# A change to a kernel

A Trainium2 kernel in raw Bass. Each change is traced through the code before it is run; then its result is given, and at the end why.

## The inputs

From the reference program:

~~~python
D_MODEL = 1024
BATCH = 1
SEQ = 256
DEPTH = 1
DEC_BATCH = 8
DEC_SEQ = 1
PAST_LEN = 2048
PAGE_SIZE = 128
MIX_W = D_MODEL
CONV_W = MIX_W // 2
CONV_GROUPS = 4
CONV_K = 3
RET_W = MIX_W // 2
RET_HEADS = 4
RET_HD = RET_W // RET_HEADS
RET_CHUNK = 128
ROPE_BASE = 10000.0
PROJ_W = 3 * CONV_W + 4 * RET_W
N_EXPERTS = 32
TOP_K = 4
D_FF = D_MODEL
SWIGLU_LIMIT = 7.0
SWIGLU_ALPHA = 1.702
EXPERT_BLOCK = 128
RMS_EPS = 1e-6
GN_EPS = 1e-5
kernel_name = "hymba_conv_retention_moe_step"
_drawn_inputs = setup_inputs
def setup_inputs(seed: int = 0) -> dict:
    key = jax.random.key(seed)
    ks = jax.random.split(key, 20)
    f32 = jnp.float32
    nrm = lambda k, s, sc: jax.random.normal(k, s, f32) * sc
    return {
        "x_prompt": nrm(ks[0], (BATCH, SEQ, D_MODEL), 1.0),
        "x_sample": nrm(ks[1], (DEC_BATCH, DEC_SEQ, D_MODEL), 1.0),
        "state_conv": nrm(ks[2], (DEPTH, DEC_BATCH, CONV_K - 1, CONV_W), 1.0),
        "state_ret": nrm(ks[3], (DEPTH, DEC_BATCH, RET_HEADS, RET_HD, RET_HD), 0.5),
        "norm_mix": 1.0 + nrm(ks[4], (DEPTH, D_MODEL), 0.02),
        "w_in": nrm(ks[5], (DEPTH, D_MODEL, PROJ_W), D_MODEL ** -0.5),
        "conv_w": nrm(ks[6], (DEPTH, CONV_K, CONV_W), CONV_K ** -0.5),
        "ret_norm": 1.0 + nrm(ks[7], (DEPTH, RET_W), 0.02),
        "w_out": nrm(ks[8], (DEPTH, MIX_W, D_MODEL), MIX_W ** -0.5),
        "norm_ffn": 1.0 + nrm(ks[9], (DEPTH, D_MODEL), 0.02),
        "w_router": nrm(ks[10], (DEPTH, D_MODEL, N_EXPERTS), D_MODEL ** -0.5),
        "b_router": nrm(ks[11], (DEPTH, N_EXPERTS), 0.01),
        "w_up": nrm(ks[12], (DEPTH, N_EXPERTS, D_MODEL, 2 * D_FF), D_MODEL ** -0.5),
        "b_up": nrm(ks[13], (DEPTH, N_EXPERTS, 2 * D_FF), 0.01),
        "w_down": nrm(ks[14], (DEPTH, N_EXPERTS, D_FF, D_MODEL), D_FF ** -0.5),
        "b_down": nrm(ks[15], (DEPTH, N_EXPERTS, D_MODEL), 0.01),
        "norm_final": 1.0 + nrm(ks[16], (D_MODEL,), 0.02),
    }
def setup_inputs(seed=0):
    import zlib
    import numpy as np
    out = dict(_drawn_inputs(seed))
    spreads = {}
    factors = {'ret_norm': 4.154, 'b_router': 2.799, 'b_up': 8.0, 'b_down': 22.117, 'norm_final': 8.176}
    for name, (base, spread) in spreads.items():
        noise = np.random.default_rng([zlib.crc32(name.encode()), seed]).standard_normal(out[name].shape)
        drawn = base * np.exp(spread * noise) if base else spread * noise
        out[name] = __import__('jax').numpy.asarray(drawn.astype(out[name].dtype))
    for name, factor in factors.items():
        out[name] = (out[name] * factor).astype(out[name].dtype)
    return out
~~~

## The kernel

This version passes the check below. Parts that the changes do not touch are left out, as marked.

~~~python
from contextlib import ExitStack
import concourse.bass as bass
from concourse import mybir
F32 = mybir.dt.float32
BF16 = mybir.dt.bfloat16
I32 = mybir.dt.int32
U32 = mybir.dt.uint32
ALU = mybir.AluOpType
ACT = mybir.ActivationFunctionType
AX = mybir.AxisListType
P = 128
D = 1024
SEQ = 256
NS = 8
T = SEQ + NS
CT = 3
CONV_W = 512
HEADS = 4
HD = 128
CHUNK = 128
PROJ = 7 * 512
E = 32
TOP = 4
FF = 1024
KT = D // P
CAP = 64
# ... lines 27 to 31 left out
W = 256
# ... lines 33 to 40 left out
TOK = [(0, 128), (128, 128), (256, NS)]
# ... lines 42 to 44 left out
def hybrid_layer(nc, x_prompt, x_sample, state_conv, state_ret, norm_mix, w_in, conv_w, ret_norm, w_out,
# ... lines 46 to 54 left out
    with ExitStack() as top:
        def make(ctx):
            def sb(name, shape, dt=F32):
                return ctx.enter_context(nc.sbuf_tensor(name, shape, dt))
            return sb
        def sem(name):
            return top.enter_context(nc.semaphore(name))
        sb = make(top)
        ring_all = sb("ring_all", [P, RING, 4 * FF])
        ring_a, ring_b = ring_all[:, 0:FIRST, :], ring_all[:, FIRST:RING, :]
        ident = sb("ident", [P, P])
        slots = sb("slots", [P, P])
        minus_half = sb("minus_half", [P, 1])
        x_tok = sb("x_tok", [P, CT, D])
        h_tok = sb("h_tok", [P, CT, D])
        vec = sb("vec", [P, 112])
        pick = sb("pick", [P, 2, CAP])
        shared = sb("shared", [P, HEADS * (SEQ + 2)])
        pick_b = sb("pick_b", [P, CT, CAP], BF16)
        xn_s = sb("xn_s", [P, D], BF16)
        rankm = sb("rankm", [P, CT, E])
        gates = sb("gates", [P, CT, E])
        bias_up = sb("bias_up", [P, E, 2, KT])
# ... lines 78 to 83 stand in the diff
        bank = top.enter_context(nc.psum_tensor("bank", [P, 8, 512], F32))
        xn1 = shared[:, 0:D]
        xn2, rest2 = h_tok[32:32 + NS, 2, :], h_tok[64:64 + NS, 2, :]
        PIECE2 = (32, 64, 0)
        xn_p = x_tok[:].rearrange("p c d -> p (c d)").bitcast(BF16).rearrange("p (c a d) -> p c a d", c=2, a=3)
        def piece(c, a):
            return xn_p[:, c, a, :] if c < 2 else xn_s[PIECE2[a]:PIECE2[a] + NS, :]
        landed = [sem(f"landed{s}") for s in range(RING)]
        slots_in = sem("slots_in")
        pick_in = sem("pick_in")
        pick_ready = sem("pick_ready")
        first_piece = sem("first_piece")
# ... lines 96 to 103 left out
        place = {chunk: s for s, chunk in enumerate(stream)}
# ... lines 105 to 114 left out
        def last_src(p, c):
            return w_down[0, E - 1, :, p * 512:(p + 1) * 512].rearrange("(q k) n -> q k n", k=KT)[:, 4 * c:4 * c + 4]
# ... lines 117 to 124 left out
        with ExitStack() as ph:
# ... lines 126 to 133 left out
            w_ring = ring_b[:, 2, :].rearrange("p (s k w) -> p s k w", s=2, k=KT)
# ... lines 135 to 140 left out
            mix_in = carve(1, KT, T)
            tmp = carve(1, HEADS, T)
            xi = carve(1, HEADS, CHUNK)
            w_rt = lay(6176, KT, E)
            xnt = lay(0, KT, T)
            square = lay(5280, 7, P)
# ... lines 147 to 163 left out
            q_xi = h_tok[:, 0, 512:1024].rearrange("p (h n) -> p h n", h=HEADS)
            state1 = h_tok[:, 1, 512:1024].rearrange("p (h n) -> p h n", h=HEADS)
            x_raw = mix_in
            rstd_row = h_tok[:, 0, 0:T]
            diag = h_tok[:, 1, 0:T]
            ones = h_tok[:, 1, 512:512 + P]
            g_pairs = k_tok[0:4, 0, 0:2, :].rearrange("p h e -> p (h e)")
            g_fours = k_tok[0:2, 1, :, :].rearrange("p h e -> p (h e)")
            nc_t = lay(6592, HEADS, 2 + NS)
            nc_rows = shared[0:2 + NS, 0:CONV_W]
# ... lines 174 to 180 stand in the diff
            parts = [lay(3808 + 128 * c, TOK[c][1]) for c in range(CT)]
            wo_slot = [ring_b[:, pair, at:at + 2 * FF].rearrange("p (k w) -> p k w", k=4)
                       for pair in (0, 2) for at in (0, 2 * FF)]
            decay = square[:, DECAY:DECAY + HEADS, :]
            x_in = [sem(f"x_in{c}") for c in range(CT)]
            const_in = sem("const_in")
            ident_in = sem("ident_in")
            rows_in = sem("rows_in")
            misc_in = sem("misc_in")
            state_in = sem("state_in")
# ... lines 191 to 206 left out
            part_lg = sem("part_lg")
# ... lines 208 to 235 left out
            hs_in = sem("hs_in")
            h0_ready = sem("h0_ready")
            h1_ready = sem("h1_ready")
            h2_ready = sem("h2_ready")
            ht_act = sem("ht_act")
            ht_dve = sem("ht_dve")
            ht_psum1 = sem("ht_psum1")
            ssq2 = sem("ssq2")
            lg_psum = sem("lg_psum")
            top_ready = sem("top_ready")
# ... lines 246 to 251 stand in the diff
            xn_zero = sem("xn_zero")
            xn_ready = sem("xn_ready")
            xc_used = sem("xc_used")
            gated = sem("gated")
            w_rt_ready = sem("w_rt_ready")
            scale_ready = sem("scale_ready")
            eps_ready = sem("eps_ready")
            state1_out = sem("state1_out")
            state_out = sem("state_out")
            rt = qr[:, :, :].rearrange("p h n -> p (h n)")[:, CT * TOP * E:]
            logit = rt[:, 0:CT * E].rearrange("p (c e) -> p c e", c=CT)
            top8 = rt[:, 96:96 + CT * 8].rearrange("p (c e) -> p c e", c=CT)
# ... lines 264 to 270 stand in the diff
            idx8 = lay(6752, CT, 8).bitcast(U32)
            BU = (64, 96)
            junk = u_pad[:, :, 0:256]
            sg_flat = sg[:].rearrange("p h n -> p (h n)")
            hs_part = sg_flat[:, 0:2 * P]
            junk2 = sg_flat[:, 512:1024]
            h_t = [xnt[:].rearrange("p k t -> p (k t)")[:, c * D:(c + 1) * D].rearrange("p (k t) -> p k t", k=KT)
                   for c in range(2)]
            h_t.append(vt[:].rearrange("p h n -> p (h n)")[:, 512:512 + KT * NS].rearrange("p (k t) -> p k t", k=KT))
            xa = tmp.rearrange("p h t -> p (h t)")[:, 0:D]
# ... lines 281 to 283 left out
            xs = lay(1024, 2 * KT * CAP).rearrange("p (b j s) -> p b j s", b=2, j=KT)
            h_rows = shared[:, 0:FF]
            hb = lay(0, 2 * KT * CAP).rearrange("p (a j s) -> p a j s", a=2, j=KT)
            sig = lay(3200, KT, CAP)
            av = lay(3712, KT, CAP)
# ... lines 289 to 345 left out
            def mix_src(j):
                at = ORDER[j // 2] * 512 + j % 2 * W
                return w_in_v[:, :, at:at + W]
# ... lines 349 to 360 left out
            H, Y, X, HT, C = 0, 2, 3, 4, 6
# ... lines 362 to 395 left out
            def _(sp):
# ... lines 397 to 406 left out
                sp.dma_start(square[:], c_square[:, 1:8, :]).then_inc(const_in, 16)
                sp.dma_start(rope[:], c_rope).then_inc(const_in, 16)
                sp.dma_start(xi[:], c_xi[:, 0:HEADS, :]).then_inc(const_in, 16)
                sp.dma_start(zeta[:], c_xi[:, HEADS, 0:HEADS]).then_inc(const_in, 16)
                sp.dma_start(route[:], c_route).then_inc(const_in, 16)
# ... lines 412 to 414 left out
                sp.dma_start(w_rt[:], w_router[0].rearrange("(k p) e -> p k e", p=P)).then_inc(misc_in, 16)
                sp.dma_start(b_rt[:], b_router.partition_broadcast(P)[:, 0, :]).then_inc(misc_in, 16)
                for half, p0 in enumerate(BU):
                    sp.dma_start(x_tok[p0:p0 + E, 2, :], b_up[0, :, half * FF:(half + 1) * FF]).then_inc(bu_in, 16)
# ... lines 419 to 496 left out
            def _(pool):
                pool.memset(minus_half[:], -0.5).then_inc(g_chain, 1)
                chain = [1]
                def root(out, in_, eps, n):
                    chain[0] += 1
                    pool.tensor_scalar(out, in_, eps, None, ALU.add).then_inc(g_chain, 1)
                    pool.wait_ge(g_chain, chain[0])
                    return pool.tensor_tensor(out, out, minus_half[0:n].broadcast_to(list(out.shape)), ALU.pow)
                def scale(summed, at):
                    for i, c in enumerate(FIRST_IN):
# ... lines 507 to 511 left out
                pool.memset(xn_s[:], 0.0).then_inc(xn_zero, 1)
                def summed_squares(out, a, b):
                    chain[0] += 1
                    pool.tensor_tensor(small[:, out:out + 1], small[:, a:a + 1], small[:, b:b + 1], ALU.add).then_inc(g_chain, 1)
# ... lines 516 to 524 left out
                pool.tensor_scalar(small[:, 7:8], small[:, 7:8], RMS_EPS, None, ALU.add).then_inc(g_chain, 1)
# ... lines 526 to 535 left out
                def last_root(c0, c1, i):
                    pool.wait_ge(fin_ssq, c1)
                    pool.tensor_tensor(st[:, 6 + c0:6 + c1], st[:, c0:c1], st[:, 3 + c0:3 + c1], ALU.add).then_inc(fin_chain, 1)
# ... lines 539 to 545 left out
            def _(pe):
# ... lines 547 to 551 left out
                for i, c in enumerate(FIRST_IN):
# ... lines 553 to 558 left out
                def project(j):
                    for m in range(4):
# ... lines 561 to 574 left out
                        for k in range(KT):
# ... lines 576 to 580 left out
                            mm = pe.matmul(bank[:, i % 4, 0:T], w_ring[:, slot, k, m % 2 * P:(m % 2 + 1) * P],
                                           xnt[:, k, :] if j else x_raw[:, k, :], start=(k == 0), stop=(k == KT - 1))
# ... lines 583 to 587 left out
                first = project(0)
                next(first)
# ... lines 590 to 592 left out
                for _ in range(3):
                    next(first)
# ... lines 595 to 602 left out
                pe.wait_ge(const_in, 16 * 5)
# ... lines 604 to 612 left out
                for b, (src, c) in enumerate(((kr, 0), (kr, 1), (vt, 0), (vt, 1))):
# ... lines 614 to 653 left out
                for h in range(HEADS):
                    pe.matmul(bank[:, 4 + h, 0:T], square[:, MEAN, :], tmp[:, h, :],
                              start=True, stop=True).then_inc(gn_psum, 1)
                next(last)
                for h in range(HEADS):
                    pe.wait_ge(dev_ready, h + 1)
                    pe.matmul(bank[:, 4 + h, 0:T], square[:, MEAN, :], vt[:, h, :],
# ... lines 661 to 669 left out
                def out_rows(c, i, ks=range(4)):
# ... lines 671 to 673 left out
                    for a in ks:
# ... lines 675 to 679 left out
                    if late and 3 in ks:
                        mm.then_inc(wo_psum, 1)
                def out_quarter(q, late, ks=range(4)):
                    for a in ks:
                        k = a if late else 4 + a
                        mm = pe.matmul(bank[:, C1[q], 0:W], mix_in[:, k, P:SEQ], wo_slot[2 + late][:, a, q * W:(q + 1) * W],
                                       start=(late == 0 and a == 0), stop=(late == 1 and a == 3))
                    if 3 in ks and (late or q == 1):
# ... lines 688 to 695 left out
                                           start=(late == 0 and a == 0), stop=(late == 1 and a == 3))
                    if late:
                        mm.then_inc(ws_psum, 1)
                def turn_rows(c, ks, b):
                    for i, k in enumerate(ks):
                        mm = turn(bank[:, b, i * P:(i + 1) * P], h_tok[:, c, k * P:(k + 1) * P], P)
                    mm.then_inc(ht_psum1, 1)
                def part_logits(c, ks):
                    n = TOK[c][1]
                    at = P if c == 2 else 0
# ... lines 706 to 724 stand in the diff
                    out_rows(0, i)
                    if i == 2:
                        pe.wait_ge(h0_ready, 1)
                        turn_rows(0, range(0, 4), HT0[0])
                    out_samples(i)
                out_rows(1, 0)
                pe.wait_ge(h0_ready, 2)
                turn_rows(0, range(4, KT), HT0[1])
                out_rows(1, 1, (0, 1))
                pe.wait_ge(ht_act, 2)
                pe.wait_ge(w_rt_ready, 2)
                part_logits(0, range(KT))
                out_rows(1, 1, (2,))
                pe.wait_ge(part_lg, 2)
                logits(0)
                out_rows(1, 1, (3,))
                pe.wait_ge(h2_ready, 1)
                pe.wait_ge(hs_copied, 4)
                for k in range(KT):
                    mm = turn(bank[:, HTS, k * NS:(k + 1) * NS], h_tok[0:NS, 2, k * P:(k + 1) * P], NS)
                mm.then_inc(ht_psum1, 1)
                out_quarter(0, 0)
                pe.wait_ge(ht_act, 3)
                part_logits(2, range(KT))
                out_quarter(1, 0, (0,))
                pe.wait_ge(part_lg, 4)
                pe.wait_ge(mask_ready, 1)
# ... lines 752 to 758 stand in the diff
                part_logits(1, range(0, 4))
                out_quarter(1, 1, (0, 1))
                pe.wait_ge(h1_ready, 2)
# ... lines 762 to 783 stand in the diff
                            for half in range(2):
                                at = half * 512 + p * W
# ... lines 786 to 811 stand in the diff
                        mm = pe.transpose(bank[:, C1[p], j % 2 * P:(j % 2 + 1) * P], xg[:, at:at + 2 * P - 1:2], ident[:])
# ... lines 813 to 819 stand in the diff
                        pe.wait_ge(spread_copied, n)
                    elif n >= 3:
                        pe.wait_ge(spread_copied, n - 2)
                    else:
                        pe.wait_ge(xs_ready, n)
                    if isinstance(n, int) and n == 1:
                        pe.wait_ge(third, 2)
                        pe.wait_ge(third, 3)
                    parts = [(pick_b[:, c, :], xn_p[:, c, a, :]) for c in range(2) for a in range(3)]
                    parts.append((pick_b[0:64 + NS, 2, :], xn_s[0:64 + NS, :]))
                    for i, (marks, rows) in enumerate(parts):
                        for half in range(2):
                            mm = pe.matmul(bank[half * CAP:(half + 1) * CAP, X, :], marks, rows[:, half * 512:(half + 1) * 512],
                                           start=(i == 0), stop=(i == len(parts) - 1))
                    mm.then_inc(xg_psum, 1)
                def turn_x(n):
                    pe.wait_ge(xg_copied, n + 1)
                    for j in range(4):
                        mm = pe.transpose(bank[:, X, j * P:(j + 1) * P], xg[:, j:j + 4 * P - 3:4], ident[:])
                    mm.then_inc(xt_psum, 1)
                def turn_marks(n, gathered):
# ... lines 841 to 844 left out
                    for c, (t0, m) in enumerate(TOK):
                        mm = pe.transpose(bank[:, X, t0:t0 + m], gated_pick[0:m, c, :], ident[0:m, 0:m])
                    mm.then_inc(spread_psum, 1)
                def up(n, j, src):
                    x = xs[:, n % 2 if isinstance(n, int) else 0, j, :]
                    for b in range(2):
                        for half in range(2):
                            mm = pe.matmul(bank[half * CAP:(half + 1) * CAP, up_bank(n) + b, :].rearrange("q (k p) -> q p k", k=KT), x,
                                           src[:, half * FF + b * 512:half * FF + (b + 1) * 512],
                                           start=(j == 0), stop=(j == KT - 1))
                    return mm
                def turn_h(n):
# ... lines 857 to 859 left out
                    for j in range(KT):
# ... lines 861 to 863 left out
                def down(i, src):
                    for k in range(2):
                        for half in range(2):
                            mm = pe.matmul(bank[half * CAP:(half + 1) * CAP, Y, :], av[:, 2 * i + k, :],
                                           src[:, k * D + half * 512:k * D + (half + 1) * 512],
                                           start=(i == 0 and k == 0), stop=(i == KT // 2 - 1 and k == 1))
# ... lines 870 to 916 left out
                def down_last(p, j, src):
                    for half in range(2):
                        mm = pe.matmul(bank[half * CAP:(half + 1) * CAP, YL[p], 0:256], av_last[:, j, :],
                                       src[:, j * 512 + half * 256:j * 512 + (half + 1) * 256],
                                       start=(j == 0), stop=(j == KT - 1))
# ... lines 922 to 950 left out
                def ups(n):
# ... lines 952 to 961 left out
                    for j in range(KT):
                        if n == 0 and j == 2:
                            pe.wait_ge(xs_ready, 1)
                        s = place["u", n, j // 2]
                        await_half(s, j % 2)
                        mm = up(n, j, part(s, j))
                        if j % 2:
                            mm.then_inc(mm_done, 1)
                        elif s < HALVES:
                            mm.then_inc(half_used, 1)
                        if j == 0 and n == 1:
                            turn_h(0)
# ... lines 974 to 979 stand in the diff
                            turn_x(n + 1)
                        if j == 5 and n > 0:
                            turn_marks(n - 1, min(n + 2, E))
                        if j == 7 and n == E - 1:
                            turn_marks(n, E)
                        if j == 6 and n == 0:
                            pe.wait_ge(bu_ready, 2)
                            pe.wait_ge(gates_ready, 1)
                            for c, (t0, m) in enumerate(TOK):
# ... lines 989 to 993 left out
                def downs(n):
# ... lines 995 to 997 left out
                    for i in range(KT // 2):
# ... lines 999 to 1009 left out
                def downs_last():
                    pe.wait_ge(act_ready, E)
                    for p in range(2):
# ... lines 1013 to 1015 left out
                        for j in range(KT):
                            if j == KT // 2:
                                pe.wait_ge(last_in[p], 16)
                            mm = down_last(p, j, ring(s))
                            if j == KT - 1:
# ... lines 1021 to 1055 left out
            def _(act):
# ... lines 1057 to 1059 left out
                for i, c in enumerate(FIRST_IN):
# ... lines 1061 to 1067 left out
                nc.scalar.activation(rstd_row, bank[:, 4, 0:T], ACT.Copy).then_inc(rstd_spread, 1)
                def out(j, dst, fn=ACT.Copy):
# ... lines 1070 to 1073 left out
                nc.scalar.activation(vec[:, 96:104].rearrange("p (c k) -> p k c", k=2),
                                     bank[:, 7, 96:104].rearrange("p (k c) -> p k c", k=2), ACT.Copy)
                nc.scalar.activation(vec[:, 104:112].rearrange("p (c k) -> p k c", k=4),
                                     bank[:, 7, 104:112].rearrange("p (k c) -> p k c", k=4), ACT.Copy)
                nc.scalar.activation(vec[:, 8:96], bank[:, 7, 8:96], ACT.Copy).then_inc(vec_ready, 1)
# ... lines 1079 to 1082 left out
                nc.scalar.activation(sample32, bank[0:HEADS * NS, 7, 0:3 * HD].rearrange("p (a d) -> p a d", a=3),
                                     ACT.Copy).then_inc(s_tok, 1)
# ... lines 1085 to 1088 left out
                for b, dst in ((0, k_tok), (1, k_tok), (2, v_tok), (3, v_tok)):
                    act.wait_ge(kv_tok_psum, b + 1)
                    for h in range(HEADS):
                        ins = nc.scalar.activation(dst[:, b % 2, h, :], bank[:, 4 + b, h * HD:(h + 1) * HD], ACT.Copy,
                                                   scale=zeta[:, h:h + 1] if b < 2 else 1.0)
                    ins.then_inc(kv_tok, 1)
                out(3, mix_in[:, 0:4])
                act.wait_ge(rotated, 3)
                for c in range(2):
                    act.wait_ge(o_psum, c + 1)
                    nc.scalar.activation(tmp[:, :, c * P:(c + 1) * P],
                                         bank[:, 4 + c, :].rearrange("p (h n) -> p h n", h=HEADS),
                                         ACT.Copy).then_inc(o_ready, 1)
# ... lines 1102 to 1110 left out
                nc.scalar.activation(nc_rows, bank[0:2 + NS, 4, :], ACT.Copy).then_inc(ncv_rows, 1)
# ... lines 1112 to 1115 left out
                def keep_turned(dst, b):
                    m = dst.shape[1]
                    nc.scalar.activation(dst, bank[:, b, 0:m * P].rearrange("p (k t) -> p k t", k=m),
                                         ACT.Copy).then_inc(ht_act, 1)
                def normalize(i, c, dst):
                    n = TOK[c][1]
                    act.wait_ge(scale_ready, CT + i + 1)
                    nc.scalar.activation(dst, h_tok[0:n, c, :], ACT.Copy,
                                         scale=small[0:n, 9 + c:10 + c]).then_inc(xn_ready, 1)
                def first(i, c, src):
                    act.wait_ge(xn_ready, i + 1)
                    nc.scalar.activation(piece(c, 0), src, ACT.Copy).then_inc(first_piece, 1)
# ... lines 1128 to 1130 left out
                keep_turned(h_t[0][:, 0:4, :], HT0[0])
                act.wait_ge(ws_psum, 2)
                for g in range(4):
                    nc.scalar.activation(hs_part[32 * g:32 * g + NS, :], bank[32 * g:32 * g + NS, 4, 0:2 * P],
                                         ACT.Copy).then_inc(hs_copied, 1)
# ... lines 1136 to 1139 left out
                keep_turned(h_t[0][:, 4:8, :], HT0[1])
                normalize(0, 0, xa)
                first(0, 0, xa)
                act.wait_ge(h2_ready, 1)
                act.wait_ge(ssq2, 2)
                square_rows(2, 0, 1024, 8)
                act.wait_ge(ht_psum1, 3)
                nc.scalar.activation(h_t[2], bank[:, HTS, 0:KT * NS].rearrange("p (k t) -> p k t", k=KT),
                                     ACT.Copy).then_inc(ht_act, 1)
                act.wait_ge(h1_ready, 1)
                act.wait_ge(ssq2, 3)
                square_rows(1, 0, 512, 7)
                act.wait_ge(ht_psum1, 4)
                keep_turned(h_t[1][:, 0:4, :], HT1[0])
# ... lines 1154 to 1159 stand in the diff
                act.wait_ge(ht_psum1, 5)
                keep_turned(h_t[1][:, 4:6, :], HT1[1])
# ... lines 1162 to 1178 stand in the diff
                act.wait_ge(rest_ready, 3)
                nc.scalar.activation(piece(2, 1), rest2, ACT.Copy).then_inc(second, 1)
                for b in range(2):
                    nc.scalar.activation(bias_up[:, :, :, 4 * b:4 * b + 4].rearrange("p e h j -> p j h e"),
                                         bank[:, BUP[b], 0:KT * E].rearrange("p (j h e) -> p j h e", h=2, e=E),
                                         ACT.Copy).then_inc(bu_ready, 1)
                for i, c in enumerate((0, 2, 1)):
                    act.wait_ge(top_ready, i + 1)
                    nc.scalar.activation(gate[:, c, :], gate[:, c, :], ACT.Exp).then_inc(exp_ready, 1)
                def gather_out(n):
# ... lines 1189 to 1191 left out
                    nc.scalar.activation(xg[:], bank[:, X, :], ACT.Copy).then_inc(xg_copied, 1)
                def spread_out(n):
# ... lines 1194 to 1196 left out
                    nc.scalar.activation(spread[:, n % 2 if isinstance(n, int) else 0, 0:T], bank[:, X, 0:T],
                                         ACT.Copy).then_inc(spread_copied, 1)
                def h_out(n):
# ... lines 1200 to 1202 left out
                    for b in range(2):
                        nc.scalar.activation(h_rows.rearrange("p (k b q) -> p b k q", k=KT, b=2)[:, b],
                                             bank[:, up_bank(n) + b, :].rearrange("p (k q) -> p k q", k=KT),
                                             ACT.Copy).then_inc(h_copied, 1)
# ... lines 1207 to 1211 left out
                def y_out(n):
# ... lines 1213 to 1215 left out
                    nc.scalar.activation(y_rows[:], bank[:, Y, :], ACT.Copy).then_inc(y_copied, 1)
                def y_out_last(p):
# ... lines 1218 to 1220 left out
                    nc.scalar.activation(y_rows[:, p * 256:(p + 1) * 256], bank[:, YL[p], 0:256],
                                         ACT.Copy).then_inc(y_copied, 1)
# ... lines 1223 to 1227 left out
                for n in range(E):
# ... lines 1229 to 1234 left out
                    if n == 0:
                        act.wait_ge(gt_psum, 1)
                        nc.scalar.activation(gt[:], bank[0:E, C, 0:T], ACT.Copy).then_inc(gt_ready, 1)
# ... lines 1238 to 1277 left out
                for c in range(CT):
# ... lines 1279 to 1281 left out
                    nc.scalar.activation(h_tok[0:n, c, 0:512], weighted[c], ACT.Copy,
                                         scale=st[0:n, 6 + c:7 + c]).then_inc(fin_rows, 1)
            @block.vector
            def _(dve):
                chain = [0]
                def link(ins):
                    chain[0] += 1
                    ins.then_inc(v_chain, 1)
                    dve.wait_ge(v_chain, chain[0])
                tt, ts, stt = nc.vector.tensor_tensor, nc.vector.tensor_scalar, nc.vector.scalar_tensor_tensor
# ... lines 1292 to 1304 left out
                weigh_norm(x_raw[:, :, SEQ:T], bank[:, 3, 0:KT * NS].rearrange("p (k t) -> p k t", k=KT), 0, KT, NS, 4)
# ... lines 1306 to 1309 left out
                for i, c in enumerate(FIRST_IN):
# ... lines 1311 to 1314 left out
                dve.wait_ge(xt_dve, 5)
                tt(xnt[:], x_raw[:], rstd_row.rearrange("p (a t) -> p a t", a=1).broadcast_to([P, KT, T]),
                   ALU.mult).then_inc(xt_dve, 1)
                for m in range(4):
                    dve.wait_ge(proj_psum, m + 1)
                    tt(kr[:, m, :], bank[:, m, 0:T], rstd_row, ALU.mult).then_inc(proj_out, 1)
                dve.wait_ge(const_in, 16 * 5)
                dve.wait_ge(vec_ready, 1)
                dve.wait_ge(misc_in, 32)
                for k in range(KT):
# ... lines 1325 to 1330 stand in the diff
                    sin = rope[:, 1:2, :].broadcast_to([P, HEADS, T])
                    tt(tmp[0:64], t[64:128], sin[64:128], ALU.mult).then_inc(v_chain, 1)
                    link(tt(tmp[64:128], t[0:64], sin[0:64], ALU.mult))
                    link(tt(t[:, :, :], t[:, :, :], cos, ALU.mult))
                    if scaled:
                        link(tt(t[:, :, :], t[:, :, :], tmp[:, :, :], ALU.add))
                        ts(t[:, :, :], t[:, :, :], HD ** -0.5, None, ALU.mult).then_inc(rotated, 1)
                        dve.wait_ge(rotated, 1)
                    else:
                        tt(t[:, :, :], t[:, :, :], tmp[:, :, :], ALU.add).then_inc(rotated, 1)
# ... lines 1341 to 1348 left out
                link(nc.vector.memset(u_pad[:, :, 0:2], 0.0))
                dve.wait_ge(proj_out, 12)
                for a, src in enumerate((kr, qr, vt)):
# ... lines 1352 to 1355 left out
                link(tt(outer, k_part.rearrange("p (d a) -> p d a", a=1).broadcast_to(every),
                        v_part.rearrange("p (a e) -> p a e", a=1).broadcast_to(every), ALU.mult))
                dve.wait_ge(state_in, 16)
                stt(out=state, in0=state, scalar=route[:, E + CT + HEADS * NS:E + CT + HEADS * NS + 1], in1=outer,
                    op0=ALU.mult, op1=ALU.add).then_inc(snew, 1)
                dve.wait_ge(snew, 1)
                link(tt(outer, state, q_part.rearrange("p (d a) -> p d a", a=1).broadcast_to(every), ALU.mult))
# ... lines 1363 to 1366 left out
                for i, d in enumerate((16, 8, 4, 2, 1)):
                    if i:
                        dve.wait_ge(summed, i)
                    tt(outer[:, 0:d] if d > 1 else o_part.rearrange("p (a e) -> p a e", a=1), outer[:, 0:d],
                       outer[:, d:2 * d], ALU.add).then_inc(summed, 1)
# ... lines 1372 to 1385 left out
                for h in range(HEADS):
                    ins = stt(out=state1[:, h, :], in0=state1[:, h, :], scalar=float(gammas[h][1]),
                              in1=bank[:, 7, h * P:(h + 1) * P], op0=ALU.mult, op1=ALU.add)
                ins.then_inc(s2_ready, 1)
                cw = lambda j, m: vec[:, 12 + j * 4 + m:13 + j * 4 + m]
                past = vec[:, 24:88].rearrange("p (b j m) -> p j m b", b=NS, j=2)
                def tap(j):
                    for m in range(4):
# ... lines 1394 to 1397 left out
                        stt(out=mix_in[:, m, 0:SEQ], in0=u_pad[:, m, j:j + SEQ], scalar=cw(j, m),
                            in1=mix_in[:, m, 0:SEQ], op0=ALU.mult, op1=ALU.add).then_inc(v_chain, 1)
                        src = past[:, 1, m, :] if j == 1 else u_s[:, m, :]
                        stt(out=mix_in[:, m, SEQ:T], in0=src, scalar=cw(j, m), in1=mix_in[:, m, SEQ:T],
                            op0=ALU.mult, op1=ALU.add).then_inc(v_chain, 1)
# ... lines 1403 to 1417 left out
                for h in range(HEADS):
                    dve.wait_ge(gn_psum, h + 1)
                    link(tt(tmp[:, h, :], tmp[:, h, :], bank[:, 4 + h, 0:T], ALU.subtract))
# ... lines 1421 to 1423 left out
                link(tt(tmp[:, :, :], tmp[:, :, :], sg[:, :, :], ALU.mult))
                gate_conv(1)
                for h in range(HEADS):
                    dve.wait_ge(std_ready, h + 1)
                    link(nc.vector.reciprocal(vt[:, h, :], vt[:, h, :]))
# ... lines 1429 to 1432 left out
                link(nc.vector.memset(rt[:, :], 0.0))
                def add_rows(c, b, count, at, done):
                    dve.wait_ge(wo_psum, count)
                    tt(h_tok[:, c, at], bank[:, b, 0:at.stop - at.start], x_tok[:, c, at], ALU.add).then_inc(done, 1)
                def keep_parts(c, count):
                    n, col = TOK[c][1], P if c == 2 else 0
                    dve.wait_ge(part_lg, count)
                    nc.vector.tensor_copy(parts[c], bank[:, PART[c], col:col + n]).then_inc(part_lg, 1)
                top = top8[:, :, 0:TOP]
                iota = route[:, 0:E]
                def choose(i, c):
# ... lines 1444 to 1456 stand in the diff
                    ins.then_inc(mask_ready, 1)
                    tt(gate[:, c, :], top[:, c, :], top8[:, c, 0:1].broadcast_to([P, TOP]), ALU.subtract).then_inc(top_ready, 1)
                def place_tokens(i, c):
                    dve.wait_ge(mask_ready, i + 1)
                    dve.wait_ge(rank_psum, i + 1)
                    link(stt(out=rankm[:, c, :], in0=bank[:, RANK[c], 0:E], scalar=1.0,
                             in1=mask[:, c, :], op0=ALU.add, op1=ALU.mult))
                    if c == 2:
                        for a in (32, 64):
                            ins = nc.vector.tensor_copy(rankm[a:a + NS, 2, :], rankm[0:NS, 2, :])
                        link(ins)
                    tt(pick[:, c - 1, :] if c else pick_b[:, 0, :], slots[:, 0:CAP],
                       rankm[:, c, 0:1].broadcast_to([P, CAP]), ALU.is_equal).then_inc(pick_in, 1)
                def remainder(c, xn, rest):
                    dve.wait_ge(first_piece, c + 1)
# ... lines 1472 to 1480 left out
                tt(h_tok[0:NS, 2, :], h_tok[0:NS, 2, :], x_tok[0:NS, 2, :], ALU.add).then_inc(h2_ready, 1)
# ... lines 1482 to 1488 left out
                add_rows(1, C1[0], 5, slice(512, 512 + W), h1_ready)
                dve.wait_ge(slots_in, 16)
                place_tokens(0, 0)
                add_rows(1, C1[1], 6, slice(512 + W, 1024), h1_ready)
                dve.wait_ge(ht_psum1, 6)
                nc.vector.tensor_copy(h_t[1][:, 6:8, :], bank[:, HT1[2], 0:256].rearrange("p (k t) -> p k t", k=2)
                                      ).then_inc(ht_dve, 1)
# ... lines 1496 to 1500 left out
                def gate_tables():
                    dve.wait_ge(exp_ready, CT)
                    link(nc.vector.tensor_reduce(gsum, gate, AX.X, ALU.add))
                    link(nc.vector.reciprocal(gsum, gsum))
                    link(tt(gate, gate, gsum.rearrange("p (c a) -> p c a", a=1).broadcast_to([P, CT, TOP]), ALU.mult))
                    link(tt(prod.rearrange("p c k e -> p (c k) e"), onehot.rearrange("p c k e -> p (c k) e"),
                            gate.rearrange("p c (k a) -> p (c k) a", a=1).broadcast_to(each), ALU.mult))
                    nc.vector.tensor_reduce(gates[:], prod.rearrange("p c k e -> p c e k"), AX.X, ALU.add).then_inc(gates_ready, 1)
                def loads():
                    dve.wait_ge(rank_psum, CT + 1)
                    link(nc.vector.tensor_copy(counts[:], bank[:, COUNT, W:W + E]))
                    nc.vector.tensor_reduce(most[:], counts[:], AX.X, ALU.max).then_inc(counted, 1)
# ... lines 1513 to 1526 left out
                def x_out(n):
# ... lines 1528 to 1530 left out
                    tt(xs[:, n % 2 if isinstance(n, int) else 0].rearrange("p (h j) s -> p j h s", h=2),
                       bank[:, X, :].rearrange("p (j h s) -> p j h s", j=4, h=2),
                       vec[:, 104:112].rearrange("p (h j a) -> p j h a", h=2, a=1).broadcast_to([P, 4, 2, CAP]),
                       ALU.mult).then_inc(xs_ready, 1)
                def bias_clamp(n, e):
# ... lines 1536 to 1540 left out
                    tt(hb[:].rearrange("p h j s -> p j h s"),
                       bank[:, HT:HT + 2, :].rearrange("p a (j h s) -> p (a j) h s", h=2, s=CAP),
                       bias_up[:, e, :, :].rearrange("p a h j -> p j h a").broadcast_to([P, KT, 2, CAP]),
                       ALU.add).then_inc(biased, 1)
# ... lines 1545 to 1547 left out
                def activate(n, used, out=av):
                    dve.wait_ge(clamped, n + 1)
                    dve.wait_ge(lin_ready, n + 1)
                    stt(out=hb[:, 1], in0=hb[:, 1], scalar=1.0, in1=hb[:, 0],
                        op0=ALU.add, op1=ALU.mult).then_inc(lin_used, 1)
# ... lines 1553 to 1557 left out
                def add(q, c, b=C):
# ... lines 1559 to 1564 left out
                    if c == 2 and isinstance(q, int) and q < CT * FOLD:
                        tt(sums, sums, bank[:, b:b + 2, 0:P], ALU.add).then_inc(comb_added, 1)
                        return
                    rows = h_tok[0:m, c, :].rearrange("p (a b) -> p a b", a=2)
                    tt(rows, rows, bank[0:m, b:b + 2, :], ALU.add).then_inc(comb_added, 1)
                def add_bias(c):
# ... lines 1571 to 1574 left out
                    tt(rows, rows, bank[0:m, C:C + 2, :], ALU.add).then_inc(bias_added, 1)
                nc.vector.memset(st[:], 0.0)
                def x_out_first(p):
                    return tt(xs[:, 0].rearrange("p (h j) s -> p j h s", h=2)[:, 2 * p:2 * p + 2],
                              bank[:, C1[p], 0:W].rearrange("p (j h s) -> p j h s", j=2, h=2),
# ... lines 1580 to 1586 left out
                remainder(2, xn2, rest2)
                third_piece(1, rest1)
                third_piece(2, rest2)
                for n in range(E):
# ... lines 1591 to 1601 left out
                    if n >= 2:
                        add(CT * (n - 2), 0)
# ... lines 1604 to 1611 left out
                    if n >= 2:
                        add(CT * (n - 2) + 1, 1)
                        add(CT * (n - 2) + 2, 2)
# ... lines 1615 to 1620 left out
                for c in range(CT):
                    add(CT * (E - 2) + c, c, CL[c % 2])
                def add_last(p, c):
# ... lines 1624 to 1629 left out
                    tt(rows, rows, bank[0:m, b:b + 2, 0:256], ALU.add).then_inc(comb_added, 1)
# ... lines 1631 to 1635 left out
                for c in range(CT):
                    add_last(1, c)
                    if c == 1:
                        dve.wait_ge(fin_part, CT)
                        ts(st[:, 0:CT], st[:, 0:CT], RMS_EPS, None, ALU.add).then_inc(fin_eps, 1)
                def next_ranks(r):
                    ts(rankm[:], rankm[:], -float(CAP), None, ALU.add).then_inc(ranks_moved, 1)
                    dve.wait_ge(ranks_moved, r)
                    dve.sem_inc(dve_passed, 1)
                def overflow(e, k):
# ... lines 1646 to 1651 left out
                    for c in range(CT):
                        add(CT + CT * n + c, c)
                def weigh_again(k):
                    dve.wait_ge(comb_added, k * CT + SUMS)
                    dve.wait_ge(fin_weighted, CT)
                    for c in range(CT):
                        ins = weigh(c)
                    ins.then_inc(weighed_again, 1)
                    dve.wait_ge(weighed_again, 1)
                    dve.wait_ge(fin_redone, CT)
                    ts(st[:, 0:CT], st[:, 0:CT], RMS_EPS, None, ALU.add).then_inc(weighed_again, 1)
                each_overflow(dve, greatest, overflow, next_ranks, weigh_again)
                for c, (t0, n) in enumerate(TOK):
                    dve.wait_ge(fin_scale, min(c, 1) + 1)
                    stt(out=h_tok[0:n, c, 512:D], in0=h_tok[0:n, c, 512:D], scalar=st[0:n, 6 + c:7 + c],
# ... lines 1667 to 1685 left out
    at = np.concatenate([np.arange(SEQ), np.full(NS, 2048)]).astype(f)
# ... lines 1687 to 1704 left out
def build(nc, inputs):
# ... lines 1706 to 1712 left out
    outs = [nc.dram_tensor(f"out_{i}", shape, F32, kind="ExternalOutput").ap() for i, shape in enumerate(_OUTS)]
# ... lines 1714 to 1722 left out
~~~

## The check

Each version is built for the chip and then run in the instruction-level simulator with its race detector on. The run must end, and the outputs must be finite and agree with the reference within bounds. A version can fail by a data race, a semaphore race, a deadlock, NaN or inf, wrong values, a read of memory that it has not written, or a refusal by the build. The simulator fills memory that was never written with NaN and refuses most reads of bytes that still belong to an earlier tile.

## Change 1, to the kernel above

~~~diff
--- before.py
+++ after.py
@@ -78,6 +78,8 @@
         counts = sb("counts", [P, E], I32)
         most = sb("most", [P, 1], I32)
         work = sb("work", [P, 6792])
+        tri_b = sb("tri_b", [P, 2, P], BF16)
+        mask = sb("mask", [P, CT, E], BF16)
         def lay(at, *shape):
             view = work[:, at:at + int(np.prod(shape))]
             return view if len(shape) == 1 else view.rearrange("p (a b) -> p a b", a=shape[0])
@@ -174,7 +176,8 @@
             b_rt = lay(6720, E)
             UPPER, MEAN, ONES, DECAY = 0, 1, 2, 3
             HTS, COUNT, BUP = 4, 7, (7, 2)
-            PART, LOGIT, RANK = (1, 1, 1), (0, 0, 7), (4, 4, 5)
+            PART, LOGIT, RANK = (1, 1, 1), ((0, 0), (1, W), (7, 0)), (4, 4, 5)
+            ABOVE, EVERY = 0, 1
             HT0, HT1 = (5, 7), (5, 0, 2)
             C1 = (3, 6)
             stack = lay(6432, E)
@@ -246,6 +249,7 @@
             exp_ready = sem("exp_ready")
             mask_ready = sem("mask_ready")
             rank_psum = sem("rank_psum")
+            tri_ready = sem("tri_ready")
             bu_in = sem("bu_in")
             bu_psum = sem("bu_psum")
             bu_ready = sem("bu_ready")
@@ -264,7 +268,6 @@
             gate = rt[:, 216:216 + CT * TOP].rearrange("p (c k) -> p c k", c=CT)
             idxf = rt[:, 228:228 + CT * TOP].rearrange("p (c k) -> p c k", c=CT)
             gsum = rt[:, 252:252 + CT]
-            mask = rt[:, 256:256 + CT * E].rearrange("p (c e) -> p c e", c=CT)
             ONEH = CT * TOP * E
             onehot = qr[:, :, :].rearrange("p h n -> p (h n)")[:, 0:ONEH].rearrange("p (c k e) -> p c k e", c=CT, k=TOP)
             prod = vt[:, :, :].rearrange("p h n -> p (h n)")[:, 0:ONEH].rearrange("p (c k e) -> p c k e", c=CT, k=TOP)
@@ -706,19 +709,28 @@
                     for k in ks:
                         g = k % 4
                         mm = pe.matmul(bank[g * E:(g + 1) * E, PART[c], at:at + n], w_rt[:, k, :], h_t[c][:, k, 0:n],
-                                       start=(k < 4), stop=(k >= 4))
-                    if KT - 1 in ks:
+                                       start=(k < 4), stop=(k >= 4 or c == 1))
+                    if c == 1 or KT - 1 in ks:
                         mm.then_inc(part_lg, 1)
                 def logits(c):
                     n = TOK[c][1]
-                    pe.matmul(bank[0:n, LOGIT[c], 0:E], parts[c], stack, start=True, stop=True).then_inc(lg_psum, 1)
+                    b, at = LOGIT[c]
+                    mm = pe.matmul(bank[0:n, b, at:at + E], parts[c], stack, start=True, stop=(c != 1))
+                    if c != 1:
+                        mm.then_inc(lg_psum, 1)
+                def whole_logits(ks):
+                    b, at = LOGIT[1]
+                    for k in ks:
+                        mm = pe.matmul(bank[:, b, at:at + E], h_t[1][:, k, :], w_rt[:, k, :], start=False, stop=(k == KT - 1))
+                    if KT - 1 in ks:
+                        mm.then_inc(lg_psum, 1)
                 def turn_bias(js):
                     for j in js:
                         mm = pe.transpose(bank[:, BUP[j // 4], j % 4 * 2 * E:(j % 4 + 1) * 2 * E],
                                           x_tok[BU[0]:P, 2, j:j + KT * P - KT + 1:KT], ident[BU[0]:P, BU[0]:P])
                     return mm
                 def rank(c, which, of, start, stop):
-                    return pe.matmul(bank[:, RANK[c], 0:E], square[:, which, :],
+                    return pe.matmul(bank[:, RANK[c], 0:E], tri_b[:, which, :],
                                      mask[:, of, :], start=start, stop=stop)
                 pe.wait_ge(gated, 1)
                 for i in range(4):
@@ -752,7 +764,8 @@
                 logits(2)
                 pe.wait_ge(h1_ready, 1)
                 turn_rows(1, range(0, 4), HT1[0])
-                rank(0, UPPER, 0, True, True).then_inc(rank_psum, 1)
+                pe.wait_ge(tri_ready, 1)
+                rank(0, ABOVE, 0, True, True).then_inc(rank_psum, 1)
                 out_quarter(1, 0, (1, 2, 3))
                 out_quarter(0, 1)
                 pe.wait_ge(ht_act, 4)
@@ -762,22 +775,17 @@
                 turn_rows(1, (4, 5), HT1[1])
                 out_quarter(1, 1, (2, 3))
                 pe.wait_ge(ht_act, 5)
-                part_logits(1, (4, 5))
+                pe.wait_ge(part_lg, 6)
+                logits(1)
+                whole_logits((4, 5))
                 pe.wait_ge(h1_ready, 3)
                 turn_rows(1, (6, 7), HT1[2])
                 pe.wait_ge(mask_ready, 2)
-                rank(2, UPPER, 2, True, False)
-                rank(2, ONES, 0, False, True).then_inc(rank_psum, 1)
+                rank(2, ABOVE, 2, True, False)
+                rank(2, EVERY, 0, False, True).then_inc(rank_psum, 1)
                 def keep_clock(count):
                     for _ in range(count):
                         pe.matmul(bank[:, BUP[0], W:2 * W], xn_p[:, 0, 0, 0:P], xn_p[:, 0, 0, 0:W], start=True, stop=True)
-                pe.wait_ge(first_piece, 1)
-                keep_clock(1)
-                pe.wait_ge(ht_dve, 1)
-                part_logits(1, (6, 7))
-                keep_clock(3)
-                pe.wait_ge(part_lg, 6)
-                logits(1)
                 def gather_first(parts, halves, start, stop):
                     for p in halves:
                         for i, (marks, rows) in enumerate(parts):
@@ -786,26 +794,30 @@
                                 mm = pe.matmul(bank[half * CAP:(half + 1) * CAP, C1[p], 0:W], marks, rows[:, at:at + W],
                                                start=(start and i == 0), stop=(stop and i == len(parts) - 1))
                     return mm
+                pe.wait_ge(first_piece, 1)
+                keep_clock(2)
+                pe.wait_ge(ht_dve, 1)
+                whole_logits((6, 7))
                 pe.wait_ge(pick_in, 1)
                 pe.wait_ge(third, 1)
                 gather_first([(pick_b[:, 0, :], xn_p[:, 0, a, :]) for a in range(3)], range(2), True, False)
-                rank(1, ONES, 0, True, False)
-                rank(1, ONES, 2, False, False)
+                rank(1, EVERY, 0, True, False)
+                rank(1, EVERY, 2, False, False)
                 pe.wait_ge(pick_in, 2)
                 pe.wait_ge(xn_ready, 2)
-                gather_first([(pick[32:32 + NS, 1, :], xn2)], range(2), False, False)
+                gather_first([(pick[32:32 + NS, 1, :], xn2)], (0,), False, False)
+                pe.wait_ge(mask_ready, 3)
+                rank(1, ABOVE, 1, False, True).then_inc(rank_psum, 1)
+                gather_first([(pick[32:32 + NS, 1, :], xn2)], (1,), False, False)
                 keep_clock(1)
-                pe.wait_ge(mask_ready, 3)
-                rank(1, UPPER, 1, False, True).then_inc(rank_psum, 1)
-                for i, c in enumerate((0, 2, 1)):
-                    mm = pe.matmul(bank[:, COUNT, W:W + E], square[:, ONES, :], mask[:, c, :], start=(i == 0), stop=(i == CT - 1))
-                mm.then_inc(rank_psum, 1)
                 pe.wait_ge(pick_in, 3)
                 pe.wait_ge(xn_ready, 3)
                 gather_first([(pick[:, 0, :], xn1)], (0,), False, True).then_inc(first_half, 1)
                 gather_first([(pick[:, 0, :], xn1)], (1,), False, True).then_inc(xg_psum, 1)
-                pe.wait_ge(bu_in, 32)
-                turn_bias(range(0, 4))
+                def count_marks():
+                    for i, c in enumerate((0, 2, 1)):
+                        mm = pe.matmul(bank[:, COUNT, W:W + E], tri_b[:, EVERY, :], mask[:, c, :], start=(i == 0), stop=(i == CT - 1))
+                    mm.then_inc(rank_psum, 1)
                 def turn_first(p):
                     for j in (2 * p, 2 * p + 1):
                         at = j // 2 * 2 * P + j % 2
@@ -813,7 +825,8 @@
                     return mm
                 pe.wait_ge(first_half, 2)
                 turn_first(0).then_inc(first_half, 1)
-                turn_bias(range(4, 8)).then_inc(bu_psum, 1)
+                pe.wait_ge(bu_in, 32)
+                turn_bias(range(0, 4))
                 def gather(n):
                     pe.wait_ge(pick_ready, n)
                     if not isinstance(n, int):
@@ -974,6 +987,8 @@
                         if j == 0 and n == 0:
                             pe.wait_ge(xg_copied, 1)
                             turn_first(1).then_inc(xt_psum, 1)
+                            count_marks()
+                            turn_bias(range(4, 8)).then_inc(bu_psum, 1)
                         if j == (1 if n else 4) and n < E - 1:
                             gather(n + 1)
                         if j == (3 if n else 6) and n < E - 1:
@@ -1154,6 +1169,8 @@
                 act.wait_ge(rest_ready, 1)
                 nc.scalar.activation(piece(0, 1), xa, ACT.Copy).then_inc(second, 1)
                 normalize(1, 2, xn2)
+                act.wait_ge(part_lg, 5)
+                nc.scalar.activation(parts[1], bank[:, PART[1], 0:P], ACT.Copy).then_inc(part_lg, 1)
                 act.wait_ge(h1_ready, 2)
                 act.wait_ge(ssq2, 4)
                 square_rows(1, 512, 512 + W, 12)
@@ -1162,17 +1179,15 @@
                 act.wait_ge(h1_ready, 3)
                 act.wait_ge(ssq2, 5)
                 square_rows(1, 512 + W, 1024, 13)
-                act.wait_ge(part_lg, 5)
-                nc.scalar.activation(parts[1], bank[:, PART[1], 0:P], ACT.Copy).then_inc(part_lg, 1)
                 act.wait_ge(out_done, 16 * 3)
                 normalize(2, 1, xn1)
                 first(2, 1, xn1)
-                act.wait_ge(xn_zero, 1)
-                first(1, 2, xn2)
                 act.wait_ge(first_half, 1)
                 nc.scalar.activation(xg[:, 0:W], bank[:, C1[0], 0:W], ACT.Copy).then_inc(first_half, 1)
                 act.wait_ge(xg_psum, 1)
                 nc.scalar.activation(xg[:, W:2 * W], bank[:, C1[1], 0:W], ACT.Copy).then_inc(xg_copied, 1)
+                act.wait_ge(xn_zero, 1)
+                first(1, 2, xn2)
                 act.wait_ge(bu_psum, 1)
                 act.wait_ge(rest_ready, 2)
                 nc.scalar.activation(piece(1, 1), rest1, ACT.Copy).then_inc(second, 1)
@@ -1325,6 +1340,9 @@
                     ins = ts(w_rt[:, k, :], w_rt[:, k, :], vec[:, 88 + k:89 + k], None, ALU.mult)
                 ins.then_inc(w_rt_ready, 1)
                 dve.wait_ge(ident_in, 16)
+                dve.wait_ge(const_in, 16 * 5)
+                nc.vector.tensor_copy(tri_b[:, ABOVE, :], square[:, UPPER, :])
+                nc.vector.tensor_copy(tri_b[:, EVERY, :], square[:, ONES, :]).then_inc(tri_ready, 1)
                 nc.vector.tensor_reduce(stack, ident[:].rearrange("p (g e) -> p e g", e=E), AX.X, ALU.add).then_inc(w_rt_ready, 1)
                 def rotate(t, scaled):
                     cos = rope[:, 0:1, :].broadcast_to([P, HEADS, T])
@@ -1444,13 +1462,14 @@
                     n = TOK[c][1]
                     dve.wait_ge(lg_psum, i + 1)
                     dve.wait_ge(scale_ready, CT + i + 1)
-                    link(stt(out=logit[0:n, c, :], in0=bank[0:n, LOGIT[c], 0:E],
+                    b, col = LOGIT[c]
+                    link(stt(out=logit[0:n, c, :], in0=bank[0:n, b, col:col + E],
                              scalar=small[0:n, 9 + c:10 + c], in1=b_rt[0:n, :], op0=ALU.mult, op1=ALU.add))
                     link(nc.vector.max(top8[:, c, :], logit[:, c, :]))
                     link(nc.vector.max_index(idx8[:, c, :], top8[:, c, :], logit[:, c, :]))
                     link(tt(onehot[:, c], iota.rearrange("p (a e) -> p a e", a=1).broadcast_to([P, TOP, E]),
                             idx8[:, c, 0:TOP].rearrange("p (k a) -> p k a", a=1).broadcast_to([P, TOP, E]), ALU.is_equal))
-                    ins = nc.vector.tensor_reduce(mask[:, c, :], onehot[:, c].rearrange("p k e -> p e k"), AX.X, ALU.add)
+                    ins = nc.vector.tensor_reduce(mask[:, c, :], onehot[:, c].rearrange("p k e -> p e k"), AX.X, ALU.max)
                     if c == 2:
                         link(ins)
                         ins = tt(mask[:, c, :], mask[:, c, :], route[:, E + c:E + c + 1].broadcast_to([P, E]), ALU.mult)
~~~

### Trace

1. The diff, in order.
   - New SBUF tensors `tri_b` [P,2,P] and `mask` [P,CT,E], both BF16. The old `mask` view in `rt` goes.
   - `LOGIT` becomes (bank, column) pairs, so chunk 1 moves to bank 1 columns 256:288. `ABOVE`, `EVERY` and the semaphore `tri_ready` are added.
   - PE: `part_logits(1)` is one pass over k 0..3. `logits(1)` opens a group that `whole_logits` continues with k 4..7. The ranks use bf16 operands.
   - PE: `logits(1)` moves earlier, `gather_first` for chunk 2 is split around `rank(1, ABOVE, 1)`, and `count_marks` and `turn_bias(4..8)` move into `ups(0)` at j == 0.
   - ACT: the `parts[1]` copy moves up, and `first(1, 2, xn2)` moves behind the `xg` copies.
   - DVE: `tri_b` copies are added, `choose` takes a column, and the mask is reduced with `ALU.max`.

2. `tri_b`. DVE waits `const_in` 80, the same count that covers the `square` load, then copies `square[:, UPPER]` and `square[:, ONES]`. Only the second copy increments `tri_ready`. Does that leave ABOVE unordered? The VectorE queue is strict FIFO according to the Trainium skill's PSUM page, and the same form stands in the passing `w_rt` loop, where only the last `ts` increments. PE waits `tri_ready` 1 before the first rank, and later ranks follow on PE's own queue. Matmul operands `tri_b` and `mask` are both bf16. Values 0 and 1 are exact in bf16, and sums are fp32 in PSUM. Closed.

3. `mask`. It is no longer covered by `memset(rt)`. Are all 128 partitions written before PE reads them? `tensor_reduce(mask[:, c, :], onehot[:, c]...)` has no partition limit, and `onehot` comes from full-height `idx8` and `iota`. For c == 2 the product with `route` follows after `link(ins)`. So each plane is written whole. `ALU.max` over 0/1 one-hots with distinct indices equals the former sum, and it does not accumulate in a low-precision output. PE waits `mask_ready` 1, 2, 3 before reading planes 0, 2, 1. DVE's own reader `place_tokens` waits `mask_ready` i+1.

4. `part_lg` by hand. Chunk 0: PE to 1, DVE to 2. Chunk 2: PE to 3, DVE to 4. Chunk 1: `c == 1` makes the single call increment, to 5. ACT waits 5 and makes 6; PE waits 6 before `logits(1)`. PE waits at 2 and 4 precede the next pass, so each increment has one possible value. The `KT - 1 in ks` branch still fires once for chunks 0 and 2, which pass `range(KT)`.

5. Does ACT's earlier wait on `part_lg` 5 close a cycle? Before it ACT needs `rest_ready` 1 and `scale_ready` 5, both from chunks 0 and 2. PE reaches `part_logits(1, range(0, 4))` after `ht_act` 4, which ACT issued earlier, and `mask_ready` 1. Afterwards ACT needs `h1_ready` 2, from `wo_psum` 5, signalled by `out_quarter(0, 1)` earlier on PE. PE's `ht_act` 5 follows the ACT copy on ACT's queue, and `h1_ready` 3 needs `out_quarter(1, 1, (2, 3))`, issued before `logits(1)`. No cycle.

6. The PSUM group in bank 1. `logits(1)` has start=True, which clears bits over the bank; the partials at columns 0:128 are already copied into `parts[1]`. `whole_logits` then adds with start=False. Is there another start in bank 1 before k = 7? Between them come `turn_rows` (6,7) in bank 2, `rank(2)` in bank 5 and `keep_clock` in bank 7. None is in bank 1. The arithmetic holds: stack folds k 0..3, and `h_t[1][:, k, :]` against `w_rt` gives tokens by experts for k 4..7, with out [128,32]. k 4,5 lie behind `ht_act` 5 and k 6,7 behind `ht_dve` 1. `lg_psum` reaches 3 only at k = 7, which DVE's third `choose` waits for.

7. Bank conflicts. ACT's read of bank 1 ends before `part_lg` 6, and DVE's read follows `lg_psum` 3. PE's later writes to banks 0 and 1 in `ups(0)` come after `mask_ready` 3. `keep_clock` writes bank 7 after `mask_ready` 2, so the DVE read of `LOGIT[2]` is over. `rank(1, EVERY, 0)` restarts bank 4 after `pick_in` 1, when the rank 0 read is done.

8. The split gather. Banks 3 and 6 keep separate groups: `gather_first(..., (0,), False, False)`, then the rank in bank 4, then `(1,)`. The rank does not touch either group. `first_half` goes 1 (PE), 2 (ACT), 3 (`turn_first(0)`), as before.

9. `count_marks` and `bu_psum` now sit in `ups(0)` after `up(0, 0)`. Could ACT or DVE wait on them before feeding that matmul? ACT increments `xg_copied` before `wait_ge(bu_psum, 1)`, so `turn_first(1)` is fed. `up(0, 0)` needs DVE's `x_out_first(0)`. The DVE calls of `gate_tables` (needs `exp_ready`, which is behind `bu_psum`) and `loads` (needs `rank_psum` 4) are on lines left out. If either stood before `x_out_first`, it would hang; printed lines do not show that. `rank_psum` still counts 1, 2, 3, 4.

10. Late `turn_bias(4..8)` reads `x_tok[64:128, 2]`. `xn_p` spans `x_tok`, and `piece(1, 1)` is floats 2048 to 2559, inside chunk 2, so an early ACT write would destroy bias rows. That write stays behind `act.wait_ge(bu_psum, 1)`, and `bu_psum` is now on the last transpose. `piece(1, 0)` ends at float 2047. The DVE `third_piece(1)` wait is not printed; the call follows `x_out_first`. `turn_bias` writes bank 2, and PE waits `bu_ready` 2 at j == 6 before `downs(0)` uses Y. `count_marks` in bank 7 uses columns 256:288, beside the bias at 0:256, and its start clears bits rather than data.

11. `first(1, 2, xn2)` later. `first_piece` still reaches 2 at chunk 1 and 3 at chunk 2; `remainder(c)` waits c+1, matching. `remainder(2)` is printed after the definition of `x_out_first`, and ACT reaches the piece without `bu_psum`. `xn_zero` still precedes the write to `xn_s`.

12. Weighing: growth is 512 + 192 bytes per partition. The riskiest new access is the split logits group in bank 1, closed by `pe.wait_ge(part_lg, 6)` and the absence of another start there. The remaining doubt is the unseen DVE order around `loads` and `gate_tables`. A pass is expected.

Verdict before the run: it passes the check (chance of passing: 79 in 100).

### Result

The version passed the check. It also gave the right result on a Trainium2 chip.

## Why change 1 passed

A near version failed with a data race:

~~~text
PsumBankConflict: PSUM bank conflict (core 0): Activation READ(bank) and the earlier PE WRITE(bank) both use PSUM bank 7, partitions 0-31, and nothing orders them: the earlier instruction is PE instruction #520 and engine Activation is only synchronized with PE instructions through #517.
Prior Instruction I-1181 :  PE Matmult out=[dt.float32@bank_set+3840:[[4096, 128], [1, 32]]] in=[dt.bfloat16@mask_set+32:[[96, 128], [1, 32]], dt.bfloat16@tri_b_set+128:[[256, 128], [1, 128]]] start_tensor_calc=False stop_tensor_calc=True tile_size=(128, 128) tile_position=(0, 0)  update:S[rank_psum]++1
[cut]
~~~

From that version to this one:

~~~diff
--- before.py
+++ after.py
@@ -988,6 +988,6 @@
                             pe.wait_ge(xg_copied, 1)
                             turn_first(1).then_inc(xt_psum, 1)
+                            count_marks()
                             turn_bias(range(4, 8)).then_inc(bu_psum, 1)
-                            count_marks()
                         if j == (1 if n else 4) and n < E - 1:
                             gather(n + 1)
~~~

The riskiest spot is PSUM bank 7, which two jobs share. `COUNT` is 7 and `BUP` is (7, 2): `count_marks` writes columns 256:288, while `turn_bias(range(0, 4))` fills 0:256, which ACT copies into `bias_up`. Disjoint columns do not help. The message counts conflicts by bank and partitions, and the Trainium skill's PSUM page says a TensorE write and a ScalarE read of one bank and quadrant collide.

ACT's only printed guard before the `bias_up` copy that covers these late writes is `act.wait_ge(bu_psum, 1)`. Here `count_marks()` is issued before `turn_bias(range(4, 8)).then_inc(bu_psum, 1)`. Matmuls complete in program order (TensorE page), so the increment covers all three count matmuls.

In the near version `count_marks()` follows the increment. The message shows exactly that: offset 3840 is 7·512 + 256, `mask_set+32` is chunk 1, the last of (0, 2, 1), and it updates `rank_psum`. ACT is synchronized through #517, and #520 is the third instruction after it; #517 is therefore likely the last bias transpose. The kernel before the change had the same protection: its count matmuls preceded both `turn_bias` calls. The near version on a chip: not run.

The trace in hindsight. The forecast was right. The deciding place was only half closed. Step 10 placed `count_marks` "beside the bias at 0:256" in bank 7 and cleared it because start "clears bits rather than data"; it did not ask whether ACT's read of that bank is ordered after the write. It noted that `bu_psum` "is now on the last transpose" but not that `count_marks()` stands ahead of it. Step 12 named bank 1 as the riskiest access instead. The pass settles step 9's open doubt: the unprinted order of `loads` and `gate_tables` causes no hang. Step 7's claim about later writes to banks 0 and 1 rested on `up_bank`, whose definition is left out, and step 10's on the unprinted wait in `third_piece`.

To carry over. When a matmul is moved next to a semaphore increment, check every reader of its PSUM bank and quadrants, not just its columns: either such a reader must wait, directly or through another engine, for an increment on the matmul or on a later matmul, transpose or drain of PE, or PE must wait before the matmul until that read is over.
